# Depth of the rotating pool of split weight tiles in the fused hybrid trunk kernel

A Trainium2 kernel in Tile, reviewed for correctness before it was run.

## The reference

~~~python
import jax, jax.numpy as jnp
from jax import lax
import numpy as np
D_MODEL = 1024
BATCH = 1
SEQ = 2048
DEPTH = 1
CHUNK = 64
N_LEFT_CHUNKS = 8
HEAD_DIM = 64
D_ATT = 3 * D_MODEL // 8
D_RET = 3 * D_MODEL // 8
D_CONV = D_MODEL - D_ATT - D_RET
D_MIX = D_ATT + D_CONV + D_RET
H_ATT = D_ATT // HEAD_DIM
H_RET = D_RET // HEAD_DIM
CONV_K = 31
REL_CLIP = 128
D_FF = 4 * D_MODEL
D_PLE = 256
ROPE_THETA = 10000.0
EPS = 1e-6
SPLIT_SIZES = [D_ATT, D_ATT, D_ATT, 2 * D_CONV, D_RET, D_RET, D_RET, D_RET]
D_IN = sum(SPLIT_SIZES)
kernel_name = "hymba_style_chunk_causal_hybrid_trunk"
def rmsnorm(x, g):
    xf = x.astype(jnp.float32)
    y = xf * lax.rsqrt(jnp.mean(xf * xf, axis=-1, keepdims=True) + EPS)
    return (y * g.astype(jnp.float32)).astype(x.dtype)
def layernorm(x, g, b):
    xf = x.astype(jnp.float32)
    mu = jnp.mean(xf, axis=-1, keepdims=True)
    var = jnp.mean(jnp.square(xf - mu), axis=-1, keepdims=True)
    y = (xf - mu) * lax.rsqrt(var + EPS)
    return (y * g.astype(jnp.float32) + b.astype(jnp.float32)).astype(x.dtype)
def to_chunk_heads(t, n_heads):
    b, s, _ = t.shape
    return t.reshape(b, s // CHUNK, CHUNK, n_heads, HEAD_DIM).transpose(0, 3, 1, 2, 4)
def from_chunk_heads(t):
    b, h, nc, c, d = t.shape
    return t.transpose(0, 2, 3, 1, 4).reshape(b, nc * c, h * d)
def chunked_attention(q, k, v, qn_g, kn_g, rel_bias):
    q = rmsnorm(to_chunk_heads(q, H_ATT), qn_g)
    k = rmsnorm(to_chunk_heads(k, H_ATT), kn_g)
    v = to_chunk_heads(v, H_ATT)
    b, h, nc, c, d = q.shape
    band = N_LEFT_CHUNKS + 1
    pad = ((0, 0), (0, 0), (N_LEFT_CHUNKS, 0), (0, 0), (0, 0))
    idx = jnp.arange(nc)[:, None] + jnp.arange(band)[None, :]
    kb = jnp.pad(k, pad)[:, :, idx].reshape(b, h, nc, band * c, d)
    vb = jnp.pad(v, pad)[:, :, idx].reshape(b, h, nc, band * c, d)
    valid = jnp.repeat(idx >= N_LEFT_CHUNKS, c, axis=1)
    q_pos = N_LEFT_CHUNKS * c + jnp.arange(c)
    rel = q_pos[:, None] - jnp.arange(band * c)[None, :]
    bias = rel_bias.astype(jnp.float32)[:, jnp.clip(rel, -REL_CLIP, REL_CLIP) + REL_CLIP]
    scores = jnp.einsum('bhncd,bhnkd->bhnck', q, kb).astype(jnp.float32) * (d ** -0.5)
    scores = scores + bias[None, :, None]
    scores = jnp.where(valid[None, None, :, None, :], scores, -1e30)
    probs = jax.nn.softmax(scores, axis=-1).astype(v.dtype)
    out = jnp.einsum('bhnck,bhnkd->bhncd', probs, vb)
    return from_chunk_heads(out)
def conformer_conv(u, conv_w, conv_b, ln_g, ln_b, pw_w, pw_b):
    a, gate = jnp.split(u, 2, axis=-1)
    glu = a * jax.nn.sigmoid(gate)
    y = lax.conv_general_dilated(
        glu, conv_w[:, None, :].astype(glu.dtype), window_strides=(1,),
        padding=[(CONV_K - 1, 0)], dimension_numbers=('NWC', 'WIO', 'NWC'),
        feature_group_count=D_CONV)
    y = layernorm(y + conv_b, ln_g, ln_b)
    y = jax.nn.silu(y)
    return y @ pw_w + pw_b
def rope(t, cos, sin):
    t1, t2 = jnp.split(t, 2, axis=-1)
    c = cos[None, :, None, :]
    s = sin[None, :, None, :]
    return jnp.concatenate([t1 * c - t2 * s, t1 * s + t2 * c], axis=-1)
def retention(q, k, v, g, gn_g):
    b, s, _ = q.shape
    nc = s // CHUNK
    pos = jnp.arange(s, dtype=jnp.float32)
    inv_freq = ROPE_THETA ** (-jnp.arange(0, HEAD_DIM, 2, dtype=jnp.float32) / HEAD_DIM)
    ang = pos[:, None] * inv_freq[None, :]
    cos, sin = jnp.cos(ang), jnp.sin(ang)
    qf = rope(q.astype(jnp.float32).reshape(b, s, H_RET, HEAD_DIM), cos, sin) * (HEAD_DIM ** -0.5)
    kf = rope(k.astype(jnp.float32).reshape(b, s, H_RET, HEAD_DIM), cos, sin)
    qc = qf.reshape(b, nc, CHUNK, H_RET, HEAD_DIM).transpose(0, 3, 1, 2, 4)
    kc = kf.reshape(b, nc, CHUNK, H_RET, HEAD_DIM).transpose(0, 3, 1, 2, 4)
    vc = to_chunk_heads(v.astype(jnp.float32), H_RET)
    log_gamma = jnp.log(1.0 - 2.0 ** (-5.0 - jnp.arange(H_RET, dtype=jnp.float32)))
    n = jnp.arange(CHUNK, dtype=jnp.float32)
    dist = jnp.abs(n[:, None] - n[None, :])
    d_intra = jnp.exp(log_gamma[:, None, None] * dist[None])
    intra = jnp.einsum('bhncm,bhnme->bhnce',
                       jnp.einsum('bhncd,bhnmd->bhncm', qc, kc) * d_intra[None, :, None], vc)
    k_dec = kc * jnp.exp(log_gamma[:, None] * (CHUNK - 1 - n)[None, :])[None, :, None, :, None]
    kv = jnp.einsum('bhnmd,bhnme->bhnde', k_dec, vc)
    chunk_decay = jnp.exp(log_gamma * CHUNK)[None, :, None, None]
    def step(state, kv_c):
        return chunk_decay * state + kv_c, state
    init = jnp.zeros((b, H_RET, HEAD_DIM, HEAD_DIM), jnp.float32)
    _, prev = lax.scan(step, init, jnp.moveaxis(kv, 2, 0))
    prev = jnp.moveaxis(prev, 0, 2)
    q_dec = qc * jnp.exp(log_gamma[:, None] * (n + 1.0)[None, :])[None, :, None, :, None]
    cross = jnp.einsum('bhncd,bhnde->bhnce', q_dec, prev)
    out = intra + cross
    mu = jnp.mean(out, axis=-1, keepdims=True)
    var = jnp.mean(jnp.square(out - mu), axis=-1, keepdims=True)
    out = from_chunk_heads((out - mu) * lax.rsqrt(var + EPS)) * gn_g.astype(jnp.float32)
    return (jax.nn.silu(g.astype(jnp.float32)) * out).astype(q.dtype)
def setup_inputs(seed: int = 0) -> dict:
    key = jax.random.key(seed)
    ks = jax.random.split(key, 24)
    f32 = jnp.float32
    def nrm(k, shape, scale):
        return jax.random.normal(k, shape, f32) * scale
    def gain(k, shape):
        return 1.0 + 0.02 * jax.random.normal(k, shape, f32)
    L = DEPTH
    return {
        "x": nrm(ks[0], (BATCH, SEQ, D_MODEL), 1.0),
        "p": nrm(ks[1], (DEPTH, BATCH, SEQ, D_PLE), 1.0),
        "norm_mix_g": gain(ks[2], (L, D_MODEL)),
        "w_in": nrm(ks[3], (L, D_MODEL, D_IN), D_MODEL ** -0.5),
        "qn_g": gain(ks[4], (L, HEAD_DIM)),
        "kn_g": gain(ks[5], (L, HEAD_DIM)),
        "rel_bias": nrm(ks[6], (L, H_ATT, 2 * REL_CLIP + 1), 0.1),
        "conv_w": nrm(ks[7], (L, CONV_K, D_CONV), CONV_K ** -0.5),
        "conv_b": nrm(ks[8], (L, D_CONV), 0.02),
        "conv_ln_g": gain(ks[9], (L, D_CONV)),
        "conv_ln_b": nrm(ks[10], (L, D_CONV), 0.02),
        "conv_pw_w": nrm(ks[11], (L, D_CONV, D_CONV), D_CONV ** -0.5),
        "conv_pw_b": nrm(ks[12], (L, D_CONV), 0.02),
        "ret_gn_g": gain(ks[13], (L, D_RET)),
        "w_o": nrm(ks[14], (L, D_MIX, D_MODEL), D_MIX ** -0.5),
        "norm_ffn_g": gain(ks[15], (L, D_MODEL)),
        "w1": nrm(ks[16], (L, D_MODEL, D_FF), D_MODEL ** -0.5),
        "w2": nrm(ks[17], (L, D_FF, D_MODEL), D_FF ** -0.5),
        "norm_ple_g": gain(ks[18], (L, D_MODEL)),
        "w_pg": nrm(ks[19], (L, D_MODEL, D_MODEL), D_MODEL ** -0.5),
        "w_ple": nrm(ks[20], (L, D_PLE, D_MODEL), D_PLE ** -0.5),
    }
def reference(x, p, norm_mix_g, w_in, qn_g, kn_g, rel_bias, conv_w, conv_b, conv_ln_g,
              conv_ln_b, conv_pw_w, conv_pw_b, ret_gn_g, w_o, norm_ffn_g, w1, w2,
              norm_ple_g, w_pg, w_ple):
    offsets = np.cumsum(SPLIT_SIZES)[:-1].tolist()
    h = x
    for i in range(DEPTH):
        xn = rmsnorm(h, norm_mix_g[i])
        proj = xn @ w_in[i]
        qa, ka, va, uc, qr, kr, vr, gr = jnp.split(proj, offsets, axis=-1)
        att = chunked_attention(qa, ka, va, qn_g[i], kn_g[i], rel_bias[i])
        conv = conformer_conv(uc, conv_w[i], conv_b[i], conv_ln_g[i], conv_ln_b[i],
                              conv_pw_w[i], conv_pw_b[i])
        ret = retention(qr, kr, vr, gr, ret_gn_g[i])
        h = h + jnp.concatenate([att, conv, ret], axis=-1) @ w_o[i]
        hn = rmsnorm(h, norm_ffn_g[i])
        h = h + jnp.square(jax.nn.relu(hn @ w1[i])) @ w2[i]
        gate = jax.nn.sigmoid(rmsnorm(h, norm_ple_g[i]) @ w_pg[i])
        h = h + gate * (p[i] @ w_ple[i])
    return h
_first_inputs = setup_inputs
def setup_inputs(seed=0):
    import zlib
    import numpy as np
    out = dict(_first_inputs(seed))
    spreads = {}
    factors = {'norm_mix_g': 3.51,
     'qn_g': 54.513,
     'kn_g': 48.306,
     'rel_bias': 133.014,
     'conv_b': 25.501,
     'conv_ln_g': 200.0,
     'conv_ln_b': 200.0,
     'conv_pw_b': 200.0,
     'ret_gn_g': 67.417,
     'norm_ffn_g': 11.27,
     'norm_ple_g': 200.0,
     'p': 8.0,
     'w_pg': 8.0,
     'w_ple': 8.0}
    for name, (base, spread) in spreads.items():
        noise = np.random.default_rng([zlib.crc32(name.encode()), seed]).standard_normal(out[name].shape)
        drawn = base * np.exp(spread * noise) if base else spread * noise
        out[name] = __import__('jax').numpy.asarray(drawn.astype(out[name].dtype))
    for name, factor in factors.items():
        out[name] = (out[name] * factor).astype(out[name].dtype)
    return out
_narrow_inputs = setup_inputs
def setup_inputs(seed=0):
    out = dict(_narrow_inputs(seed))
    wider = {'qn_g': 8.61,
     'kn_g': 7.86,
     'rel_bias': 12.0,
     'conv_ln_g': 3.11,
     'conv_ln_b': 3.01,
     'norm_ple_g': 3.16}
    for name, times in wider.items():
        mean = out[name].mean()
        out[name] = (mean + times * (out[name] - mean)).astype(out[name].dtype)
    return out
_drawn_inputs = setup_inputs
def setup_inputs(seed=0):
    import zlib
    import numpy as np
    out = dict(_drawn_inputs(seed))
    spreads = {}
    factors = {}
    for name, (base, spread) in spreads.items():
        noise = np.random.default_rng([zlib.crc32(name.encode()), seed]).standard_normal(out[name].shape)
        drawn = base * np.exp(spread * noise) if base else spread * noise
        out[name] = __import__('jax').numpy.asarray(drawn.astype(out[name].dtype))
    for name, factor in factors.items():
        out[name] = (out[name] * factor).astype(out[name].dtype)
    return out
~~~

## The kernel before

This version passed the check below.

~~~python
import math
from contextlib import ExitStack
import numpy as np
import concourse.bass as bass
import concourse.tile as tile
from concourse import mybir
from concourse.masks import make_identity
from concourse._compat import with_exitstack
F32 = mybir.dt.float32
F32R = mybir.dt.float32r
AF = mybir.ActivationFunctionType
ALU = mybir.AluOpType
AX = mybir.AxisListType
P = 128
D = 1024
S = 2048
T = 512
NB = S // T
NT = T // P
KT = D // P
HD = 64
NH = 6
NPAIR = NH // 2
NTAP = 31
DC = 256
DFF = 4096
EPS = 1e-6
UNIT = 1024
HALF = 512
AHEAD = 2500
LATE = -1000
AT, RT = (2, 4, 6), (3, 5, 7)
WOA = [(j, k) for ks in ((0, 1, 2, 3), (4, 5)) for j in range(2) for k in ks] + [(j, k) for j in range(2, KT) for k in range(6)]
@with_exitstack
def trunk(ctx, tc, a, out):
    nc = tc.nc
    V, A, G = nc.vector, nc.scalar, nc.gpsimd
    clk, posn = [0.0], [0.0]
    class PE:
        @staticmethod
        def matmul(o, x, y, start, stop):
            n = y.shape[-1]
            if y.dtype == F32R:
                clk[0] += max(n, 240) / 2200.0 * x.shape[0] / P
            else:
                clk[0] += max(4 * n * x.shape[-1] / P, 240) / 2200.0
            tc.keep_in_program_order(nc.tensor.matmul(o, x, y, start=start, stop=stop))
        @staticmethod
        def transpose(o, x, i):
            clk[0] += 240 / 2200.0
            tc.keep_in_program_order(nc.tensor.transpose(o, x, i))
    cpool = ctx.enter_context(tc.tile_pool(name="const", bufs=1))
    sp = ctx.enter_context(tc.tile_pool(name="sp", bufs=1))
    dram = ctx.enter_context(tc.tile_pool(name="dram", bufs=1, space=bass.MemoryType.DRAM))
    kept, seen = {}, {}
    ps = ctx.enter_context(tc.tile_pool(name="ps", bufs=1, space=bass.MemoryType.PSUM))
    def ctile(name, shape, src=None, dt=F32):
        t = cpool.tile(shape, dt, tag=name, name=name)
        if src is not None:
            nc.sync.dma_start(t, src)
        return t
    def stile(tag, bufs, shape, name=None, dt=F32):
        return sp.tile(list(shape), dt, tag=tag, name=name or tag, bufs=bufs)
    def rawt(name):
        return stile("raw", 2, [P, UNIT], name)
    def big(name, slot):
        return stile(f"big{slot}", 1, [P, 8, T], name, F32R)
    def anat(name):
        return stile("anat", 5, [P, 256], name)
    def rnat(name):
        return stile("rnat", 4, [P, 512], name)
    def etmp(name):
        return stile("et", 4, [P, 256], name)
    def tmp(name, n):
        return stile("t", 4, [P, n], name)
    def kv(name, shape=(P, 512), dt=F32):
        return stile("kv", 17, shape, name, dt)
    def cv(name, dt=F32, n=T):
        return stile("cv", 5, [P, n], name, dt)
    cnt = [0]
    def accb():
        return ps.tile([P, 512], F32, tag="acc", name="acc", bufs=2)
    def sb2(name):
        return ps.tile([P, 1024], F32, tag="s", name=name, bufs=2)
    def wide():
        cnt[0] += 1
        return accb() if cnt[0] % 4 < 2 else sb2("w")[:, :512]
    def rbank(name):
        return ps.tile([P, 512], F32, tag="r", name=name, bufs=1)
    def pob(name):
        return ps.tile([P, T], F32, tag="po", name=name, bufs=1)
    def f(t):
        return t.bitcast(F32)
    def wtile():
        return stile("w", 5, [P, 2, 2, HALF], "w", F32R)
    def wsplit(w, x, n, eng):
        A.activation(w[:, 0, :n], x, AF.Copy)
        eng.tensor_tensor(w[:, 1, :n], x, f(w[:, 0, :n]), ALU.subtract)
    def wstage(key, u, n=HALF):
        d = kept[key] = dram.tile([P, 2, 2, n], F32, tag="k_" + key, name="k_" + key)
        nc.sync.dma_start(d, f(u)[:, :, :, :n])
    def wunit(name, i, n=HALF):
        key = name + "_".join(map(str, i))
        seen[key] = seen.get(key, 0) + 1
        with tc.high_priority(offset=AHEAD):
            u = wtile()
            if key in kept:
                nc.sync.dma_start(f(u)[:, :, :, :n], kept[key])
            else:
                raw = rawt("raw")
                nc.sync.dma_start(raw[:, : 2 * n], a[name][i])
                for c in range(2):
                    wsplit(u[:, c], raw[:, c * n : c * n + n], n, (G, V)[c])
        if key not in kept and seen[key] == (2 if name == "w2" else 1):
            wstage(key, u, n)
        return [u[:, 0], u[:, 1]]
    def wnat(name, p, n=HALF):
        ws = [w for i in range(4) for w in wunit(name, (p, i), n)]
        return lambda k: (ws[k][:, 0, :n], ws[k][:, 1, :n])
    def wstat(name, i):
        return blocks(wunit(name, (i,)))
    def blocks(ws):
        return lambda k: tuple(ws[k // 4][:, i, (k % 4) * P : (k % 4) * P + P] for i in range(2))
    def cost(n):
        return 3 * n / 2400.0
    def stream(name, *i):
        got = {}
        def blk(n):
            if n // 8 not in got:
                got.clear()
                got[n // 8] = wunit(name, (*i, n // 8))
            return tuple(got[n // 8][n % 8 // 4][:, s, (n % 4) * P : (n % 4) * P + P] for s in range(2))
        return blk
    def mm3s(o, x, y, start, stop):
        c = cost(o.shape[-1]) / 3
        PE.matmul(o, x[0], y[0], start=start, stop=False)
        yield c
        PE.matmul(o, x[0], y[1], start=False, stop=False)
        yield c
        PE.matmul(o, x[1], y[0], start=False, stop=stop)
    def gemm(items, nk, lag, lhs, rhs, n, evac):
        items = list(items)
        banks = {}
        for step in range((len(items) - 1) * lag + nk):
            for i, it in enumerate(items):
                k = step - i * lag
                if 0 <= k < nk:
                    if k == 0:
                        banks[i] = accb()
                    yield from mm3s(banks[i][:, :n], lhs(it, k), rhs(it, k), k == 0, k == nk - 1)
                    if k == nk - 1:
                        evac(it, banks.pop(i))
                    yield cost(n) / 3
    def tok(xh, xl, k0=0):
        return lambda t, k: (xh[:, k0 + k, t * P : t * P + P], xl[:, k0 + k, t * P : t * P + P])
    def rstd(o, var, n):
        G.tensor_tensor(o, var, nhalf[:, :n], ALU.pow)
    def split_tr(b, hi, lo, scale):
        A.activation(hi, b, AF.Copy, scale=scale)
        V.scalar_tensor_tensor(lo, b, scale, f(hi), ALU.mult, ALU.subtract)
    def stat_steps(w, nk, hi, lo, o, n):
        for k in range(nk):
            yield from mm3s(o, w(k), (hi(k), lo(k)), k == 0, k == nk - 1)
            yield cost(n) / 3
    def low_last(w, nk, hi, lo, o, n):
        c = cost(n) / 3
        for k in range(nk):
            for i in range(2):
                PE.matmul(o, w(k)[i], hi(k), start=(k + i == 0), stop=False)
                yield c
        for k in range(nk):
            PE.matmul(o, w(k)[0], lo(k), start=False, stop=(k == nk - 1))
            yield c
    def sumsq(halves, junk, ss, t):
        for j in range(2):
            A.activation(junk[j], halves[j], AF.Square, scale=1.0 / 32.0, accum_out=ss[:, 2 * t + j : 2 * t + j + 1])
    def meansq(ss, c=0, n=NT):
        v = ss[:, : 2 * NT].rearrange("p (t j) -> p t j", j=2)[:, c : c + n]
        o = ss[:, 2 * NT + c : 2 * NT + c + n]
        V.scalar_tensor_tensor(o, v[:, :, 1], EPS, v[:, :, 0], ALU.add, ALU.add)
        return o
    def rms_split(j, gidx, x, sq):
        h = cur["h"][j]
        g = ng[:, gidx, j : j + 1]
        A.activation(x[0][:, j], h, AF.Copy, scale=g)
        V.scalar_tensor_tensor(x[1][:, j], h, g, f(x[0][:, j]), ALU.mult, ALU.subtract)
        if j == 0:
            A.activation(sq, h, AF.Square)
        else:
            q = tmp("q", T)
            A.activation(q, h, AF.Square)
            G.tensor_tensor(sq, sq, q, ALU.add)
    def rms_rstd(r):
        b = rbank("ms")
        sq = cur["sq"]
        for t in range(NT):
            PE.matmul(b[:, t : t + 1], sq[:, t * P : t * P + P], ones, start=True, stop=True)
        v = stile("rms", 2, [P, 2 * NT])
        V.tensor_scalar(v[:, :NT], b[:, :NT], 1.0 / D, EPS, ALU.mult, ALU.add)
        rstd(v[:, NT:], v[:, :NT], NT)
        yield
        bcast(v[:, NT:], r)
        yield
    def bcast(v, r):
        b = rbank("rb")
        for t in range(NT):
            PE.transpose(b[:, t * P : t * P + P], v[:, t : t + 1].to_broadcast([P, P]), ident)
        A.activation(r, b[:, :T], AF.Copy)
    cur = {}
    W = dict(qk=5.0, st=4.5, ts=2.0, vo=1.6, r0=3.5, r1=2.4, r2=1.8, r3=11, c1=3.5, c2=2.6, c3=0.6)
    def xnorm(blk):
        xh, xl = big("xh", 0), big("xl", 1)
        cur["x"] = xh, xl
        tk = slice(blk * T, blk * T + T)
        ss = stile("xss", 1, [P, 40])
        def stats(t):
            x = [rnat("xs") for _ in range(2)]
            with tc.high_priority(offset=AHEAD):
                for j in range(2):
                    nc.sync.dma_start(x[j], a["x"][blk * T + t * P : blk * T + t * P + P, j * 512 : j * 512 + 512])
            sumsq(x, x, ss, t)
        for k in range(KT):
            raw = rnat("xraw")
            with tc.high_priority(offset=AHEAD):
                nc.sync.dma_start(raw, a["xT"][k][:, tk])
            split_tr(raw, xh[:, k], xl[:, k], ng[:, 0, k : k + 1])
            yield
        for t in range(NT):
            stats(t)
            yield
        r = ss[:, 12:16]
        rstd(r, meansq(ss), NT)
        rk = ss[:, 16:40].rearrange("p (t n) -> p t n", n=NH)
        V.tensor_tensor(rk, kdec.unsqueeze(1).to_broadcast([P, NT, NH]),
                        r.unsqueeze(2).to_broadcast([P, NT, NH]), ALU.mult)
        cur["r"], cur["rk"] = r, rk
        yield
    def conv_proj(blk):
        xh, xl = cur["x"]
        hi, lo = (lambda k: xh[:, k]), (lambda k: xl[:, k])
        gls = []
        def sigmoid(b):
            sig = tmp("sig", T)
            V.tensor_tensor(sig, b, cur["R"], ALU.mult)
            A.activation(sig, sig, AF.Sigmoid)
            G.tensor_tensor(sig, sig, cur["R"], ALU.mult)
            return sig
        def glu(c, b, sig):
            gl = cv("gl", n=T + NTAP - 1)
            V.tensor_copy(gl[:, : NTAP - 1], hist[:, c])
            V.tensor_tensor(gl[:, NTAP - 1 :], b, sig, ALU.mult)
            V.tensor_copy(hist[:, c], gl[:, T:])
            gls.append(gl)
        if blk == 0:
            ss = [sb2("cvp") for _ in range(2)]
            bs = [s[:, i * 512 : i * 512 + 512] for s in ss for i in range(2)]
            for i in range(4):
                if i == 3:
                    cur["R"] = cv("R")
                    bcast(cur["r"], cur["R"])
                yield from stat_steps(cur["w"][i], KT, hi, lo, bs[i], T)
            for c in range(2):
                glu(c, bs[2 * c + 1], sigmoid(bs[2 * c]))
        else:
            for c in range(2):
                if c == 0:
                    cur["R"] = cv("R")
                    bcast(cur["r"], cur["R"])
                b = accb()
                yield from stat_steps(wstat("wc", 2 * c), KT, hi, lo, b, T)
                sig = sigmoid(b)
                b = accb()
                yield from stat_steps(wstat("wc", 2 * c + 1), KT, hi, lo, b, T)
                glu(c, b, sig)
        ys = []
        with tc.high_priority(offset=LATE):
            for c in range(2):
                gl = gls[c]
                y = cv("y")
                V.tensor_scalar(y, gl[:, :T], cw[:, c, 0:1], cvec[:, 0, c : c + 1], ALU.mult, ALU.add)
                for j in range(1, NTAP):
                    V.scalar_tensor_tensor(y, gl[:, j : j + T], cw[:, c, j : j + 1], y, ALU.mult, ALU.add)
                ys.append(y)
        cur["ys"] = ys
    def load_pw():
        cur["pw"] = pww = ctile("pww", [P, 2, 2 * DC], dt=F32R)
        raw = tmp("pwraw", 512)
        nc.sync.dma_start(raw, a["pw"])
        A.activation(pww[:, 0], raw, AF.Copy)
        V.tensor_tensor(pww[:, 1], raw, f(pww[:, 0]), ALU.subtract)
        yield
    def conv_mix():
        ys, pww = cur["ys"], cur["pw"]
        mh, ml = mix()
        z = [cv("z") for _ in range(2)]
        for u in range(2):
            b = rbank("cvt")
            b2 = b.rearrange("p (t n) -> p t n", n=DC)
            s6 = stile("s6", 2, [P, 20])
            for i in range(2):
                t = 2 * u + i
                for c in range(2):
                    PE.transpose(b2[:, i, c * P : c * P + P], ys[c][:, t * P : t * P + P], ident)
            for i in range(2):
                V.bn_stats(s6[:, 6 * i : 6 * i + 6], b2[:, i])
                V.bn_aggr(s6[:, 12 + 2 * i : 14 + 2 * i], s6[:, 6 * i : 6 * i + 6])
            mv = s6[:, 12:16].rearrange("p (t c) -> p t c", c=2)
            V.tensor_scalar(s6[:, 16:18], mv[:, :, 1], EPS, None, ALU.add)
            rstd(s6[:, 18:20], s6[:, 16:18], 2)
            for i in range(2):
                V.tensor_scalar(z[u][:, i * DC : i * DC + DC], b2[:, i], s6[:, 12 + 2 * i : 13 + 2 * i],
                                s6[:, 18 + i : 19 + i], ALU.subtract, ALU.mult)
            yield W["c1"]
        hl = []
        for c in range(2):
            b = rbank("cvb")
            for t in range(NT):
                PE.transpose(b[:, t * P : t * P + P], z[t // 2][:, (t % 2) * DC + c * P : (t % 2) * DC + c * P + P], ident)
            A.activation(ys[c], b, AF.Silu, bias=cvec[:, 2, c : c + 1], scale=cvec[:, 1, c : c + 1])
            yh, yl = cv("yh", F32R), cv("yl", F32R)
            A.activation(yh, ys[c], AF.Copy)
            V.tensor_tensor(yl, ys[c], f(yh), ALU.subtract)
            hl.append((yh, yl))
            yield W["c2"]
        yield W["c3"]
        for c in range(2):
            b = rbank("cpw")
            w = lambda k: tuple(pww[:, i, k * DC + c * P : k * DC + c * P + P] for i in range(2))
            for k in range(2):
                for _ in mm3s(b, w(k), hl[k], k == 0, k == 1):
                    yield 0
                yield 0
            bias = cvec[:, 3, c : c + 1]
            A.activation(mh[:, c], b, AF.Identity, bias=bias)
            V.scalar_tensor_tensor(ml[:, c], b, bias, f(mh[:, c]), ALU.add, ALU.subtract)
            yield W["c2"]
    def att_proj(p):
        xh, xl = cur["x"]
        r = cur["r"]
        nats = [None] * NT
        v = kv("v", (P, NT, P))
        cur["an", p], cur["v", p] = nats, v
        def evac(t, b):
            n = anat("an")
            raw, sq = etmp("qk"), etmp("sq")
            rt = r[:, t : t + 1]
            A.activation(raw, b[:, :256], AF.Copy, scale=rt)
            A.activation(v[:, t], b[:, 256:384], AF.Copy, scale=rt)
            A.activation(sq, raw, AF.Square)
            ss = stile("ass", 4, [P, 12])
            V.tensor_reduce(ss[:, 0:4], sq.rearrange("p (g d) -> p g d", d=HD), AX.X, ALU.add)
            V.tensor_scalar(ss[:, 4:8], ss[:, 0:4], 1.0 / HD, EPS, ALU.mult, ALU.add)
            rstd(ss[:, 8:12], ss[:, 4:8], 4)
            G.tensor_tensor(n.rearrange("p (g d) -> p g d", d=HD), raw.rearrange("p (g d) -> p g d", d=HD),
                            ss[:, 8:12].unsqueeze(2).to_broadcast([P, 4, HD]), ALU.mult)
            nats[t] = n
        rhs = wnat("wa", p, 384)
        yield from gemm(range(NT), KT, 5, tok(xh, xl), lambda t, k: rhs(k), 384, evac)
    def mix():
        if "m" not in cur:
            cur["m"] = big("mh", 2), big("ml", 3)
        return cur["m"]
    def att_mix(p):
        nats, v = cur["an", p], cur["v", p]
        kprev, vprev = kvc[p]
        hs = slice(0, HD), slice(HD, P)
        q = [kv("q", dt=F32R) for _ in range(2)]
        k = [kv("k", dt=F32R) for _ in range(2)]
        b = sb2("qkT")
        for j in range(2):
            for t in range(NT):
                PE.transpose(b[:, j * T + t * P : j * T + t * P + P], nats[t][:, j * P : j * P + P], ident)
        for j, (x, gain) in enumerate(((q, qg), (k, kg))):
            split_tr(b[:, j * T : j * T + T], x[0], x[1], gain[:, 0:1])
        yield W["qk"]
        rs = stile("rs", 2, [P, 16])
        bias = []
        for h in range(2):
            bt = stile("bias", 2, [P, 640])
            with tc.high_priority(offset=200):
                nc.sync.dma_start(bt, a["bias"][2 * p + h])
            bias.append(bt)
        po = pob("po")
        def scores(t):
            x = slice(t * P, t * P + P)
            ss = [sb2("sc") for _ in range(2)]
            c0 = t * P if kprev is not None else 512
            c1 = 512 + (t + 1) * P
            segs = [(k, 0, 512, c1 - 512)]
            if kprev is not None:
                segs.append((kprev, c0, c0, 512 - c0))
            for kk, ko, so, n in segs:
                for i, (a_, b_) in enumerate(((0, 0), (0, 1), (1, 0))):
                    for h in range(2):
                        PE.matmul(ss[h][:, so : so + n], q[a_][hs[h], x], kk[b_][hs[h], ko : ko + n],
                                  start=(i == 0), stop=(i == 2))
            n = c1 - c0
            out = []
            for h, s in enumerate(ss):
                pt = tmp("pt", 640)
                nm = stile("nm", 3, [P, 1])
                V.tensor_tensor_reduce(pt[:, :n], s[:, c0:c1], bias[h][:, 640 - n :], -1.0, 3e38,
                                       ALU.add, ALU.min, nm[:, 0:1])
                A.activation(pt[:, :n], pt[:, :n], AF.Exp, bias=nm[:, 0:1], scale=-1.0,
                             accum_out=rs[:, 2 * t + h : 2 * t + h + 1])
                out.append((s, pt, c0 // P, n // P))
            return out
        def trans(t, h, s, pt, g0, nch):
            n = nch * P
            for c in range(nch):
                PE.transpose(s[:, c * P : c * P + P], pt[:, c * P : c * P + P], ident)
            pT = tmp("pT", 640)
            if h == 0:
                A.activation(pT[:, :n], s[:, :n], AF.Copy)
            else:
                V.tensor_copy(pT[:, :n], s[:, :n])
            return pT
        def values(t, pT, g0, nch):
            for c in range(nch):
                g = g0 + c
                vv = vprev[:, g] if g < 4 else v[:, g - 4]
                for h in range(2):
                    hr = slice(h * HD, h * HD + HD)
                    PE.matmul(po[hr, t * P : t * P + P], vv[:, hr], pT[h][:, c * P : c * P + P],
                              start=(c == 0), stop=(c == nch - 1))
        sc = []
        def both(t):
            sc[:] = scores(t)
            return clk[0] + W["st"]
        rdy = both(0)
        pT = span = None
        for t in range(NT):
            yield rdy - clk[0]
            if t:
                values(t - 1, pT, *span)
            pT = [trans(t, h, *sc[h]) for h in range(2)]
            span = sc[0][2:]
            yield W["ts"]
            if t < NT - 1:
                rdy = both(t + 1)
        V.reciprocal(rs[:, 8:16], rs[:, 0:8])
        rb = tmp("rb", T).rearrange("p (t n) -> p t n", n=P)
        V.tensor_copy(rb.rearrange("p t (h d) -> p (t h) d", d=HD),
                      rs[:, 8:16].unsqueeze(2).to_broadcast([P, 8, HD]))
        yield W["vo"]
        b = sb2("rT")
        for i in range(NT):
            PE.transpose(b[:, i * P : i * P + P], rb[:, i], ident)
        rT = tmp("rT", T)
        A.activation(rT, b[:, :T], AF.Copy)
        values(NT - 1, pT, *span)
        yield 0
        kvc[p] = k, v
        mh, ml = mix()
        V.tensor_tensor(rT, po, rT, ALU.mult)
        A.activation(mh[:, AT[p]], rT, AF.Copy)
        V.tensor_tensor(ml[:, AT[p]], rT, f(mh[:, AT[p]]), ALU.subtract)
        yield 0
    def ret_proj(blk, p):
        xh, xl = cur["x"]
        r, rk = cur["r"], cur["rk"]
        if p == 0:
            cs = cur["cs"] = stile("cs", 1, [P, NT, 96])
            with tc.high_priority(offset=200):
                nc.sync.dma_start(cs, a["rope"][blk])
        cs = cur["cs"]
        nats = [None] * NT
        cur["rn", p] = nats
        def evac(t, b):
            n = rnat("rn")
            raw, rb = etmp("rqk"), etmp("rb")
            rt = r[:, t : t + 1]
            A.activation(raw, b[:, :256], AF.Copy, scale=rt)
            for h in range(2):
                x = slice(256 + h * HD, 256 + h * HD + HD)
                A.activation(n[:, x], b[:, x], AF.Copy, scale=rk[:, t, 2 * p + h : 2 * p + h + 1])
            A.activation(n[:, 384:], b[:, 384:], AF.Copy, scale=rt)
            bc = lambda x, m: x.unsqueeze(1).to_broadcast([P, m, 32])
            r4 = raw.rearrange("p (g s d) -> p g s d", s=2, d=32)
            b4 = rb.rearrange("p (g s d) -> p g s d", s=2, d=32)
            V.tensor_tensor(b4[:, :, 0], r4[:, :, 1], bc(cs[:, t, 32:64], 4), ALU.mult)
            V.tensor_tensor(b4[:, :, 1], r4[:, :, 0], bc(cs[:, t, 64:], 4), ALU.mult)
            V.tensor_tensor(n[:, :256].rearrange("p (g d) -> p g d", d=32), raw.rearrange("p (g d) -> p g d", d=32),
                            bc(cs[:, t, :32], 8), ALU.mult)
            G.tensor_tensor(n[:, :256], n[:, :256], rb, ALU.add)
            e = etmp("e")[:, :P]
            A.activation(e, n[:, 384:], AF.Exp, scale=-1.0)
            V.tensor_scalar(e, e, 1.0, None, ALU.add)
            V.reciprocal(e, e)
            G.tensor_tensor(n[:, 384:], n[:, 384:], e, ALU.mult)
            nats[t] = n
        rhs = wnat("wr", p)
        yield from gemm(range(NT), KT, 5, tok(xh, xl), lambda t, k: rhs(k), 512, evac)
    def ret_mix(p):
        ns = cur["rn", p]
        hrs = slice(0, HD), slice(HD, P)
        now, nxt = st[p]
        st[p].reverse()
        b = rbank("rkv")
        for t in range(NT):
            PE.matmul(b[:, t * P : t * P + P], ns[t][:, P : 2 * P], ns[t][:, 256:384], start=True, stop=True)
        states = [now] + stm + [nxt]
        for t in range(NT):
            for hr in hrs:
                V.scalar_tensor_tensor(states[t + 1][hr, hr], states[t][hr, hr], gstate[hr, p : p + 1],
                                       b[hr, t * P + hr.start : t * P + hr.stop], ALU.mult, ALU.add)
        yield W["r0"]
        b = rbank("rqT")
        for t in range(NT):
            PE.transpose(b[:, t * P : t * P + P], ns[t][:, :P], ident)
        qT = stile("rq", 1, [P, T])
        for h, hr in enumerate(hrs):
            V.tensor_copy(qz[hr, :, h], b[hr].rearrange("p (t n) -> p t n", n=P))
        A.activation(qT, b, AF.Copy)
        yield W["r1"]
        b = rbank("rkT")
        for t in range(NT):
            PE.transpose(b[:, t * P : t * P + P], ns[t][:, P : 2 * P], ident)
        kT = stile("rk", 1, [P, T])
        A.activation(kT, b, AF.Copy)
        yield W["r1"]
        at = stile("rat", 1, [P, NT, 2 * P])
        mask = rmask[:, 2 * p : 2 * p + 2].rearrange("p h n -> p (h n)").unsqueeze(1).to_broadcast([P, 2, 2 * P])
        for u in range(2):
            b = rbank("rsc")
            for i in range(2):
                t = 2 * u + i
                PE.matmul(b[:, i * 256 : i * 256 + 256], kT[:, t * P : t * P + P],
                          qz[:, t].rearrange("p h n -> p (h n)"), start=True, stop=True)
            V.tensor_tensor(at[:, 2 * u : 2 * u + 2], b.rearrange("p (t n) -> p t n", n=256), mask, ALU.mult)
            yield W["r2"]
        b = rbank("rout")
        for t in range(NT):
            PE.matmul(b[:, t * P : t * P + P], qT[:, t * P : t * P + P], states[t], start=True, stop=False)
            for h in range(2):
                PE.matmul(b[:, t * P + h * HD : t * P + h * HD + HD], at[:, t, h * P : h * P + P],
                          ns[t][:, 256 + h * HD : 256 + h * HD + HD], start=False, stop=(h == 1))
        o = stile("ro", 1, [P, T])
        A.activation(o, b, AF.Copy)
        g6 = stile("g6", 1, [P, 80])
        mv = g6[:, 48:64].rearrange("p (g c) -> p g c", c=2)
        for g in range(8):
            V.bn_stats(g6[:, 6 * g : 6 * g + 6], o[:, g * HD : g * HD + HD])
            V.bn_aggr(g6[:, 48 + 2 * g : 50 + 2 * g], g6[:, 6 * g : 6 * g + 6])
        V.tensor_tensor(g6[:, 64:72].rearrange("p (t h) -> p t h", h=2), mv[:, :, 1].rearrange("p (t h) -> p t h", h=2),
                        geps[:, 2 * p : 2 * p + 2].unsqueeze(1).to_broadcast([P, NT, 2]), ALU.add)
        rstd(g6[:, 72:80], g6[:, 64:72], 8)
        o3 = o.rearrange("p (g d) -> p g d", d=HD)
        V.tensor_tensor(o3, o3, mv[:, :, 0].unsqueeze(2).to_broadcast([P, 8, HD]), ALU.subtract)
        G.tensor_tensor(o3, o3, g6[:, 72:80].unsqueeze(2).to_broadcast([P, 8, HD]), ALU.mult)
        for t in range(NT):
            x = slice(t * P, t * P + P)
            G.tensor_tensor(o[:, x], o[:, x], ns[t][:, 384:], ALU.mult)
        yield W["r3"]
        mh, ml = mix()
        b = rbank("roT")
        for t in range(NT):
            PE.transpose(b[:, t * P : t * P + P], o[:, t * P : t * P + P], ident)
        split_tr(b, mh[:, RT[p]], ml[:, RT[p]], gng[:, p : p + 1])
        yield 0
    def wo_a(blk):
        mh, ml = mix()
        tk = slice(blk * T, blk * T + T)
        h = cur["h"] = [kv("h") for _ in range(KT)]
        with tc.high_priority(offset=AHEAD):
            for j in range(KT):
                nc.sync.dma_start(h[j], a["xT"][j][:, tk])
        w = stream("w_oa")
        banks = {}
        for i, (j, k) in enumerate(WOA):
            if k == 0:
                banks[j] = accb()
            yield from mm3s(banks[j], w(i), (mh[:, k], ml[:, k]), k == 0, k == 5)
            if k == 5:
                with tc.high_priority(offset=60):
                    V.tensor_tensor(h[j], h[j], banks.pop(j), ALU.add)
            yield cost(T) / 3
    def wo_b():
        mh, ml = mix()
        h = cur["h"]
        x = cur["x2"] = big("xh", 0), big("xl", 1)
        sq = cur["sq"] = rnat("sq")
        cur["r2"] = None
        w = stream("w_ob")
        for j in range(KT):
            b = wide()
            for k in range(2):
                yield from mm3s(b, w(2 * j + k), (mh[:, 6 + k], ml[:, 6 + k]), k == 0, k == 1)
                if k == 1:
                    with tc.high_priority(offset=60):
                        V.tensor_tensor(h[j], h[j], b, ALU.add)
                    rms_split(j, 1, x, sq)
                yield cost(T) / 3
        del cur["m"]
    def norm2():
        r = cv("r2")
        for _ in rms_rstd(r):
            yield
        cur["r2"] = r
    def ffn1(g):
        hid = cur["hid", g] = big("hid", 2 + g % 2)
        xh, xl = cur["x2"]
        held = []
        def evac(j, b):
            r = tmp("r", T)
            s = tmp("s", T)
            V.scalar_tensor_tensor(r, b, 0.0, cur["r2"], ALU.max, ALU.mult)
            G.tensor_tensor(s, r, r, ALU.mult)
            A.activation(hid[:, j], r, AF.Square)
            V.tensor_tensor(hid[:, 4 + j], s, f(hid[:, j]), ALU.subtract)
        for j in range(4):
            b = wide()
            steps = (low_last if g == j == 0 else stat_steps)(wstat("w1", 4 * g + j), KT, lambda k: xh[:, k], lambda k: xl[:, k], b, T)
            for c in steps:
                while held and cur["r2"] is not None:
                    evac(*held.pop(0))
                yield c
            held.append((j, b))
        while held:
            evac(*held.pop(0))
    def ffn2(g, last):
        h, hid = cur["h"], cur["hid", g]
        if last:
            x = cur["x3"] = big("xh", 0), big("xl", 1)
            sq = cur["sq"] = cv("sq")
        w = stream("w2", g)
        for j in range(KT):
            b = wide()
            for k in range(4):
                yield from mm3s(b, w(4 * j + k), (hid[:, k], hid[:, 4 + k]), k == 0, k == 3)
                if k == 3:
                    V.tensor_tensor(h[j], h[j], b, ALU.add)
                    if last:
                        rms_split(j, 2, x, sq)
                yield cost(T) / 3
    def late():
        x = cur["x3"] = big("xh", 2), big("xl", 3)
        sq = cur["sq"] = rnat("sq")
        for j in range(KT):
            rms_split(j, 2, x, sq)
            yield
    def late_rstd():
        cur["r3"] = stile("ro", 1, [P, T], "r3")
        yield from rms_rstd(cur["r3"])
    def ple_load(blk):
        pt = cur["pt"] = []
        with tc.high_priority(offset=AHEAD):
            for k in range(2):
                raw = tmp("praw", T)
                nc.sync.dma_start(raw, a["pT"][k][:, blk * T : blk * T + T])
                ph, pl = f(rnat("ph")).bitcast(F32R), f(rnat("pl")).bitcast(F32R)
                A.activation(ph, raw, AF.Copy)
                G.tensor_tensor(pl, raw, f(ph), ALU.subtract)
                pt.append((ph, pl))
        yield
    def gate(blk, half):
        xh, xl = cur["x3"]
        h = cur["h"]
        tk = slice(blk * T, blk * T + T)
        pt = cur["pt"]
        w = stream("w_g", half)
        for i in range(4):
            j = 4 * half + i
            end = blk == NB - 1 and j == KT - 1
            ws = [w(10 * i + k) for k in range(10)]
            for x in (slice(0, T // 2), slice(T // 2, T)) if end else (slice(0, T),):
                n = x.stop - x.start
                gt = tmp("gate", T)[:, :n]
                o = None
                for k in (*range(2), *range(2, 10)) if j == 0 else (*range(2, 10), *range(2)):
                    if k == 0:
                        o = e = sb2("ple")[:, :n]
                    elif k == 2:
                        o = b = accb()[:, :n]
                    y = pt[k] if k < 2 else (xh[:, k - 2], xl[:, k - 2])
                    yield from mm3s(o, ws[k], (y[0][:, x], y[1][:, x]), k in (0, 2), k in (1, 9))
                    if k == 9:
                        V.tensor_tensor(gt, b, cur["r3"][:, x], ALU.mult)
                        A.activation(gt, gt, AF.Sigmoid)
                    if k == (9 if j == 0 else 1):
                        V.tensor_tensor(gt, gt, e, ALU.mult)
                        (V if end else G).tensor_tensor(h[j][:, x], h[j][:, x], gt, ALU.add)
                        nc.sync.dma_start(out[j * P : j * P + P, blk * T + x.start : blk * T + x.stop], h[j][:, x])
                    yield cost(n) / 3
    kvc = [(None, None)] * NPAIR
    ng_ = DFF // 512
    segs, start = [], {}
    total = [0.0]
    def seg(name, gen, c):
        start[name] = (total[0], c)
        segs.append(gen)
        total[0] += c
    cP, cA = 32 * cost(512), 32 * cost(384)
    for b in range(NB):
        seg(("conv", b), lambda b=b: conv_proj(b), cP)
        if b:
            for half in range(2):
                seg(("gate", b - 1, half), lambda b=b, half=half: gate(b - 1, half), cP + 8 * cost(512))
        for p in range(NPAIR):
            seg(("ap", b, p), lambda p=p: att_proj(p), cA)
            seg(("rp", b, p), lambda b=b, p=p: ret_proj(b, p), cP)
        seg(("woa", b), lambda b=b: wo_a(b), 48 * cost(512))
        seg(("wob", b), wo_b, 16 * cost(512))
        seg(("g1", b, 0), lambda: ffn1(0), cP)
        for g in range(ng_):
            if g + 1 < ng_:
                seg(("g1", b, g + 1), lambda g=g: ffn1(g + 1), cP)
            seg(("g2", b, g), lambda b=b, g=g: ffn2(g, g == ng_ - 1 and b == NB - 1), cP)
    for half in range(2):
        seg(("gate", NB - 1, half), lambda half=half: gate(NB - 1, half), cP + 8 * cost(512))
    tasks = []
    AS, RS, RT0, CS, CE, RE, LE, LF, NE, NF, GE, GF, AS0, CS0, CE0 = 0.4, 0.35, 0.03, 0.4, 0.5, 0.95, 0.4, 0.7, 0.4, 0.55, 0.16, 0.22, 0.4, 0.5, 0.5
    def at(name, frac):
        s, c = start[name]
        return s + frac * c
    def spread(n, t0, t1):
        return [t0 + (t1 - t0) * i / (n - 1) for i in range(n)]
    def place(gen, ts):
        tasks.append([ts, gen, None])
    chains = [[], []]
    def chain(i, gen, start, end):
        chains[i].append([start, end, gen, None, 0.0])
    L = NB - 1
    place(load_pw, [at(("ap", 0, 0), 0.5)])
    for b in range(NB):
        if b:
            place(lambda b=b: xnorm(b), spread(13, at(("g2", b - 1, 6), 0.05), at(("g2", b - 1, 7), 0.95)))
            place(late, spread(8, at(("conv", b), 0.01), at(("conv", b), LE)))
            place(lambda b=b: ple_load(b - 1), [at(("conv", b), 0.3)])
            place(late_rstd, [at(("conv", b), LF), at(("conv", b), LF + 0.28)])
        if b:
            chain(1, conv_mix, at(("ap", b, 0), CS), at(("ap", b, 1), CE))
        for p in range(NPAIR):
            nxt = ("rp", b, p + 1) if p < 2 else ("wob", b)
            chain(0, lambda p=p: att_mix(p), at(("rp", b, p), AS if b or p else AS0), at(nxt, AS if p < 2 else 0.0))
            chain(1, lambda p=p: ret_mix(p), at(("ap", b, p + 1), RS) if p < 2 else at(("woa", b), RT0),
                  at(nxt, RE if p < 2 else 0.0))
            if b == 0 and p == 0:
                chain(1, conv_mix, at(("ap", b, 1), CS0), at(("rp", b, 2), CE0))
        place(norm2, [at(("g1", b, 0), NE), at(("g1", b, 0), NF)])
    place(lambda: ple_load(L), [at(("g2", L, 7), 0.0)])
    place(late_rstd, [at(("gate", L, 0), GE), at(("gate", L, 0), GF)])
    def advance(pos):
        posn[0] = pos
        for t in list(tasks):
            while t[0] and t[0][0] <= pos:
                t[0].pop(0)
                if t[2] is None:
                    t[2] = t[1]()
                next(t[2], None)
            if not t[0]:
                for _ in t[2]:
                    pass
                tasks.remove(t)
        for c in chains:
            while c and c[0][0] <= pos:
                t = c[0]
                if t[1] > pos and clk[0] < t[4]:
                    break
                if t[3] is None:
                    t[3] = t[2]()
                try:
                    d = next(t[3])
                    t[4] = clk[0] + d + 0.01
                except StopIteration:
                    c.pop(0)
    with tc.high_priority(offset=AHEAD):
        nhalf = ctile("nhalf", [P, 8])
        G.memset(nhalf, -0.5)
        ng = ctile("ng", [P, 3, KT])
        ident = ctile("ident", [P, P])
        make_identity(nc, ident)
        ones = ctile("ones", [P, 1])
        A.activation(ones, nhalf[:, 0:1], AF.Copy, scale=-2.0)
        kdec = ctile("kdec", [P, NH], a["kdec"])
    first = xnorm(0)
    raw = rawt("raw")
    u = wtile()
    with tc.high_priority(offset=3 * AHEAD):
        nc.sync.dma_start(ng, a["norm_g"])
    for c in range(2):
        with tc.high_priority(offset=AHEAD):
            next(first)
        x = slice(c * HALF, c * HALF + HALF)
        with tc.high_priority(offset=2 * AHEAD):
            nc.sync.dma_start(raw[:, x], a["wc"][0][:, x])
        with tc.high_priority(offset=AHEAD):
            wsplit(u[:, c], raw[:, x], HALF, V)
    wstage("wc0", u)
    cur["w"] = [blocks([u[:, 0], u[:, 1]])]
    for k in range(2, KT):
        next(first)
        if k == 3:
            cur["w"].append(wstat("wc", 1))
    cur["w"] += [wstat("wc", i) for i in (2, 3)]
    for _ in first:
        pass
    qg = ctile("qg", [P, 1], a["qn_g"])
    V.tensor_scalar(qg, qg, HD ** -0.5, None, ALU.mult)
    kg = ctile("kg", [P, 1], a["kn_g"])
    cw = ctile("cw", [P, 2, NTAP], a["conv_w"])
    cvec = ctile("cvec", [P, 4, 2], a["cvec"])
    gng = ctile("gng", [P, NPAIR], a["ret_gn_g"])
    rmask = ctile("rmask", [P, NH, P], a["rmask"])
    geps = ctile("geps", [P, NH], a["geps"])
    gstate = ctile("gstate", [P, NPAIR], a["gstate"])
    hist = ctile("hist", [P, 2, NTAP - 1])
    G.memset(hist, 0.0)
    qz = ctile("qz", [P, NT, 2, P])
    G.memset(qz, 0.0)
    st = []
    for p in range(NPAIR):
        st.append([ctile(f"st{p}{i}", [P, P]) for i in range(2)])
        for x in st[p]:
            G.memset(x, 0.0)
    stm = [ctile(f"stm{i}", [P, P]) for i in range(NT - 1)]
    for x in stm:
        G.memset(x, 0.0)
    pos = 0.0
    for gen in segs:
        for c in gen():
            pos += c
            advance(pos)
    advance(1e9)
def _consts():
    pos = np.arange(S, dtype=np.float32)
    inv = np.float32(10000.0) ** (-np.arange(0, HD, 2, dtype=np.float32) / np.float32(HD))
    ang = pos[:, None] * inv[None, :]
    cs = np.concatenate([np.cos(ang), -np.sin(ang), np.sin(ang)], axis=1).astype(np.float32)
    rope = cs.reshape(NB, NT, P, 96).transpose(0, 2, 1, 3)
    g = 1.0 - 2.0 ** (-5.0 - np.arange(NH, dtype=np.float64))
    lg = np.log(g)
    n = np.arange(P)
    k_, q_ = n[:, None], n[None, :]
    same = (k_ // 64) == (q_ // 64)
    dist = np.where(same, np.abs(q_ - k_), q_ - k_)
    keep = same | (q_ > k_)
    ex = dist - (q_ + 1) - (127 - k_)
    mask = np.where(keep[:, None, :], np.exp(lg[None, :, None] * ex[:, None, :]), 0.0)
    qd = np.exp(lg[None, :] * (n[:, None] + 1)) / 8.0
    kd = np.exp(lg[None, :] * (127 - n[:, None]))
    gst = np.repeat(np.exp(lg * P).reshape(NPAIR, 2).T, HD, axis=0)
    c = lambda x: np.ascontiguousarray(x, dtype=np.float32)
    return dict(rope=c(rope), rmask=c(mask), kdec=c(kd), geps=c(EPS / (qd * qd)), gstate=c(gst))
def _layout(i):
    c = np.ascontiguousarray
    o = {}
    o["x"] = i["x"][0]
    o["pT"] = c(i["p"][0, 0].T).reshape(2, P, S)
    o["xT"] = c(i["x"][0].T).reshape(KT, P, S)
    o["norm_g"] = c(np.stack([i["norm_mix_g"][0], i["norm_ffn_g"][0], i["norm_ple_g"][0]]).reshape(3, KT, P).transpose(2, 0, 1))
    win = i["w_in"][0]
    def units(cols, nu):
        n = cols.shape[1]
        nk = cols.shape[0] // (nu * P)
        return cols.reshape(nu, nk, P, n).transpose(0, 2, 1, 3).reshape(nu, P, nk * n)
    def pair(offs, p):
        return np.concatenate([win[:, f + p * P : f + p * P + P] for f in offs], axis=1)
    o["wa"] = c(np.stack([units(pair((0, 384, 768), p), 4) for p in range(NPAIR)]))
    o["wr"] = c(np.stack([units(pair((1664, 2048, 2432, 2816), p), 4) for p in range(NPAIR)]))
    o["wc"] = c(np.concatenate([units(win[:, f : f + P], 1) for f in (1408, 1152, 1536, 1280)]))
    o["pw"] = c(units(i["conv_pw_w"][0], 1)[0])
    wo = i["w_o"][0].reshape(8, P, D)[[3, 4, 0, 5, 1, 6, 2, 7]].reshape(D, D)
    def blocks(w, order):
        b = [w[k * P : k * P + P, j * P : j * P + P] for j, k in order]
        return np.concatenate(b, axis=1).reshape(P, -1, 8 * P).transpose(1, 0, 2)
    o["w_oa"] = c(blocks(wo, WOA))
    o["w_ob"] = c(blocks(wo, [(j, k) for j in range(KT) for k in (6, 7)]))
    w1 = i["w1"][0]
    o["w1"] = c(np.concatenate([units(w1[:, f : f + P], 1) for f in range(0, DFF, P)]))
    w2 = i["w2"][0]
    o["w2"] = c(np.stack([blocks(w2, [(j, 4 * g + k) for j in range(KT) for k in range(4)]) for g in range(8)]))
    wg = np.concatenate([i["w_ple"][0], i["w_pg"][0]], axis=0)
    o["w_g"] = c(np.stack([blocks(wg, [(4 * f + j, k) for j in range(4) for k in range(10)]) for f in range(2)]))
    q = np.arange(P)[:, None]
    j = np.arange(640)[None, :]
    rel = np.clip(512 + q - j, -128, 128) + 128
    dead = ((q < 64) & (j >= 576)) | ((q >= 64) & (j < 64))
    o["bias"] = c(np.where(dead[None], np.float32(-1e30), i["rel_bias"][0][:, rel]))
    o["qn_g"] = c(np.tile(i["qn_g"][0], 2)[:, None])
    o["kn_g"] = c(np.tile(i["kn_g"][0], 2)[:, None])
    o["conv_w"] = c(i["conv_w"][0].T.reshape(2, P, NTAP).transpose(1, 0, 2))
    o["cvec"] = c(np.stack([i[k][0].reshape(2, P) for k in ("conv_b", "conv_ln_g", "conv_ln_b", "conv_pw_b")]).transpose(2, 0, 1))
    o["ret_gn_g"] = c(i["ret_gn_g"][0].reshape(NPAIR, P).T)
    o.update(_consts())
    return o
def kernel(**inputs):
    import concourse.bacc as _bacc
    from concourse.bass_utils import run_bass_kernel_spmd as _run
    nc = _bacc.Bacc("TRN2", target_bir_lowering=False, num_devices=1, dynamic_dma_scratch_size=1024)
    arrays, aps = {}, {}
    for name, arr in _layout({k: np.asarray(v) for k, v in inputs.items()}).items():
        arr = np.ascontiguousarray(arr)
        arrays[f"in_{name}_dram"] = arr
        aps[name] = nc.dram_tensor(f"in_{name}_dram", arr.shape, mybir.dt.from_np(arr.dtype), kind="ExternalInput").ap()
    o = nc.dram_tensor("out_0_dram", (D, S), F32, kind="ExternalOutput").ap()
    with tile.TileContext(nc) as tc:
        trunk(tc, aps, o)
    r = _run(nc, [arrays], core_ids=[0])
    return np.ascontiguousarray(r.results[0]["out_0_dram"].T).reshape(1, S, D)
~~~

## The change

The kernel streams its large weight matrices through one rotating SBUF tag, `w`, whose tiles hold the high and low float32r parts of a unit of at most 128 x 1024. The change raises that tag from five slots to six. Loads issued at `tc.high_priority(offset=AHEAD)` can then run one unit further ahead of the tensor engine. Arithmetic, layouts and instruction order in the source stay as they were.

~~~diff
--- before.py
+++ after.py
@@ -91,9 +91,9 @@
         return ps.tile([P, T], F32, tag="po", name=name, bufs=1)
     def f(t):
         return t.bitcast(F32)
     def wtile():
-        return stile("w", 5, [P, 2, 2, HALF], "w", F32R)
+        return stile("w", 6, [P, 2, 2, HALF], "w", F32R)
     def wsplit(w, x, n, eng):
         A.activation(w[:, 0, :n], x, AF.Copy)
         eng.tensor_tensor(w[:, 1, :n], x, f(w[:, 0, :n]), ALU.subtract)
     def wstage(key, u, n=HALF):
~~~

## The check

The check is the build for the chip, then a run in the instruction-level simulator with its race detector on. The run must end, and the outputs must be finite and agree with the reference within bounds. The ways it can end:

A. it passes
B. a data race: two accesses to the same memory (SBUF, PSUM or DRAM) that nothing orders, a PSUM bank conflict among them
C. a semaphore race: a wait that different increments can meet, or an increment or clear that is not ordered with a wait and can change what the wait sees
D. deadlock or hang: instructions wait on each other for ever, whether the build finds the cycle, the simulator stops, or the run times out
E. NaN or inf turns up in an output or on the way
F. wrong values: finite, but they differ from the reference by more than the check allows
G. a read of memory that was never written or still holds another tile's data, or an access out of bounds
H. the build refuses the kernel: no space, an operand or instruction that the hardware rules do not allow, or a check of the builder such as low-precision accumulation
I. the chip stops the program with an error

## The review, before the run

The only edit is `stile("w", 6, ...)` in `wtile()`. It adds no instruction and changes no operand, so the first question is space.

**Cost of the slot.** A `[P, 2, 2, HALF]` tile in F32R takes 2·2·512·4 = 8192 bytes per partition. Five slots took 40960 bytes and six take 49152.

**Pool `sp`, bytes per partition:**
- `raw`: 2·4096 = 8192.
- `big0` to `big3`: 4·16384 = 65536.
- `anat`: 5·1024 = 5120.
- `rnat`: 4·2048 = 8192.
- `et`: 4·1024 = 4096.
- `t`: 4·2560 = 10240, because the 640-wide `pt` and `pT` set the slot size.
- `kv`: 17·2048 = 34816.
- `cv`: 5·2176 = 10880, because `gl` is 542 wide and is padded to 32 bytes.
- `bias`: 2·2560 = 5120.
- `cs`: 1536.
- `rq`, `rk` and `ro`: 2048 each, 6144 together.
- `rat`: 4096.
- `g6`, `xss`, `rms`, `s6`, `ass`, `rs` and `nm`: 1216 together.

Without `w` this is 165184. It becomes 206144 with five slots and 214336 with six.

**Pool `const`:** `pww` 4096, `qz` 4096, `rmask` 3072, six `st` tiles 3072, three `stm` tiles 1536, `ident` 512. `cw`, `hist`, `ng` and the small vectors add 896. The sum is 17280.

**Totals:** 223424 before and 231616 after.

**Limit.** The Trainium skill's SBUF page gives trn2 224 KiB active per partition, which is 229376 bytes, less the DMA descriptor scratch. The kernel has already cut that scratch with `dynamic_dma_scratch_size=1024`. Read as bytes per partition, that leaves 228352.

The old version fits with about 4928 bytes to spare, less than one 8192-byte slot. The new one is about 3264 over. It exceeds the physical 229376 by 2240 even with no scratch at all. Dropping all 32-byte padding recovers only about 384 bytes, so rounding in this count cannot save it.

**Can anything overlap?** `cpool` and `sp` are both entered through `ctx.enter_context` and live until the kernel ends. Each tag keeps its own `bufs` slots at the size of its largest tile. Every tag counted is instantiated on the normal path. The DRAM pool `dram` takes no SBUF. Nothing shrinks to pay for the slot.

**The rest, supposing it fitted:**
- PSUM: `acc` 2 banks, `s` 2·2, `r` 1, `po` 1. That is exactly 8 and unchanged.
- Slot deadlock: `wnat` holds four `w` tiles at once. `gate` gathers ten blocks in `ws`, spanning at most three units. Five slots were enough and a sixth only loosens the waits.
- Reuse in flight: `w` tiles are ordinary pool tiles, so Tile orders a slot's next write after the matmuls and the `wstage` store that read it.
- Kept copies: `wstage` writes `kept[key]` and later trips load it. The DRAM tile's write and read are tracked, and the edit does not touch them.
- Partial units: 384-wide `wa` units write and read only `[:, :, :, :n]`, so the unused tail is never read.
- Semaphores: none are written by hand; Tile generates them all.
- Numerics: the `wsplit` pair and the three-product `mm3s` order are unchanged.

The place that deserves least trust is the slot count in `wtile()`, against the sum of all tags in `sp` and `const`. The failure would come during the build, when the pools are given addresses, before any instruction is simulated.

Chances: A 4%, B 0.5%, C 0.5%, D 1%, E 0.3%, F 0.7%, G 0.5%, H 92%, I 0.5%.

Forecast: H.

## The result

The version was refused by the build.

~~~text
ValueError: Not enough space for pool "sp" with 209.3125 kb per partition, max_allocated=0 in MemoryType.SB. There was 205.96875 kb per partition left
  Pool allocated at kernel.py:53
  line 898, in kernel: trunk(tc, aps, o)
~~~

## Why

**The fault.** One line causes it:

`return stile("w", 6, [P, 2, 2, HALF], "w", F32R)`

The builder ran out of SBUF for the pool opened by `sp = ctx.enter_context(tc.tile_pool(name="sp", bufs=1))`. That is line 53 of the file, the line the message names. The traceback stands in `trunk(tc, aps, o)`, so the failure came while the kernel was being built, before anything was simulated.

**What the line costs.** `stile` passes its second argument as `bufs`. A tag reserves that many slots, each as large as the tag's largest tile. A `w` tile takes 2·2·512·4 = 8192 bytes in each partition. Five slots took 40960 bytes and six take 49152.

**What the message says, in bytes:**
- 209.3125 kb is 214336 bytes, the size of `sp`. It equals the review's sum over the tags of `sp` to the byte.
- 205.96875 kb is 210912 bytes, the space left for `sp`.
- The shortfall is 214336 − 210912 = 3424 bytes per partition.

With five slots `sp` needs 206144 bytes, or 201.3125 kb. Against the same space that leaves 4768 bytes. The earlier version passed with less free space than one more `w` slot needs, and the change asked for 8192.

**Why nothing absorbs it.** `cpool` is opened before `sp`, and both stay open through `ctx` until `trunk` returns. By count `cpool` takes 17280 bytes. No other tag was made smaller in the change. PSUM and DRAM tiles live elsewhere.

**Repair.** None is shown. The smallest is to put the count back to `stile("w", 5, ...)`. That is the version before the change, which passed the check. It cures the fault, since the pool is then small enough, and silences nothing. Keeping six slots at this size, with the scratch as it is, would need at least 3424 bytes per partition freed elsewhere in `sp` or `const`. Cutting slots from another tag, `kv` for instance, could free that much, but whether its tiles' lifetimes allow it is not run.

Apart from the other SBUF tags that fill the space, the kernel has no part in the failure: not the matmul order, the `wstage` copies, the PSUM tags and the `tc.high_priority` blocks.

**What is not settled.** The space left plus the counted 17280 bytes is 228192. That is 1184 bytes below 224 KiB. The 1024 of `dynamic_dma_scratch_size=1024`, taken as bytes per partition, explains all but 160, and nothing shown says what holds those. The meaning of `max_allocated=0` is not shown either. Whether a sixth slot would have helped the speed, or worked at all once it fitted, is not run.

## On a chip

The limit is the chip's own and not merely the checker's: `sp` and `const` together count to 231616 bytes per partition, 2240 more than the 224 KiB that the Trainium skill's SBUF page gives as active on trn2, with an unbacked address hole above it. The build stops first, so no program reaches a chip; the sum rests on the code and the tool's figure for `sp`.

## The review in hindsight

The review was right, and the deciding step was to price the slot at 8192 bytes and then add up every tag of both SBUF pools. Its figure of 214336 bytes for `sp` is exactly the 209.3125 kb in the message. Among the details that made that exact were the padding of the small tiles, `t` sized by the 640-wide `pt` and `pT`, and `cv` sized by the 542-wide `gl` with padding.

The second useful step was to test the conclusion against its own uncertainty. The total passes the physical 229376 bytes by 2240 even with no scratch, while all the 32-byte padding together is only about 384 bytes.

One small flaw is real. The review took the usable space as 228352 bytes less `const`, which gives 211072 for `sp`; the tool had 210912. Its "about 3264 over" should be 3424, and its spare of 4928 before the change should be 4768. The 160 bytes are not visible in the code, and they do not change the answer.

## What to carry to other kernels

When a change raises `bufs` on a tag, multiply the added slots by the largest tile of that tag and compare the product with the SBUF still free per partition, which means summing every tag of every SBUF pool open at the same time. A kernel that passes may have less room left than one more slot needs: here 4768 bytes were free and the slot took 8192. Check that the overshoot is larger than the doubt in the count, such as padding and reserved scratch, before relying on it.
